# Hybrid layer: two FFNs, attention beside an S5 scan, norms

A Trainium2 kernel in Tile, and a series of changes to it. Each change is traced through the code, then its result is given.

The kernel keeps 256 tokens of width 2048 in `h` and adds to it a half-weighted FFN, a mixer of attention and an S5 scan, and a second half-weighted FFN, then normalises and stores. The weights of the FFNs and projections arrive by DMA as `raw` tiles, are split into `hi` and `lo` F32R parts, and three matmuls per tile pair accumulate in PSUM `mm` banks. `wtiles` calls `tick` after each pair of weight tiles, and `tick` steps the side generators: `prepare` during the first FFN, then `s5_run` and `attend_all` during the projections. Short-lived and medium-lived tiles share the 49 slots of tag `wk`, and PSUM is divided into 4 `mm`, 2 `tp` and 2 `sd` banks. Tracked reads and writes order the engines, and slots of a tag are handed out in the order in which the code first writes its tiles.

## The inputs

The reference program's inputs, by name, type and shape:

~~~text
x: float32 [1, 256, 2048]
ffn1_norm: float32 [1, 2048]
ffn1_w1: float32 [1, 2048, 5632]
ffn1_w3: float32 [1, 2048, 5632]
ffn1_w2: float32 [1, 5632, 2048]
mix_norm: float32 [1, 2048]
w_in: float32 [1, 2048, 3608]
cmp_pe_k: float32 [1, 32, 128]
cmp_w1_k: float32 [1, 4096, 128]
cmp_b1_k: float32 [1, 128]
cmp_w2_k: float32 [1, 128, 128]
cmp_pe_v: float32 [1, 32, 128]
cmp_w1_v: float32 [1, 4096, 128]
cmp_b1_v: float32 [1, 128]
cmp_w2_v: float32 [1, 128, 128]
rel_bias: float32 [32, 8]
ssm_lam_re: float32 [1, 64, 64]
ssm_lam_im: float32 [1, 64, 64]
ssm_log_step: float32 [1, 64]
ssm_b_re: float32 [1, 64, 64, 16]
ssm_b_im: float32 [1, 64, 64, 16]
ssm_c_re: float32 [1, 64, 16, 64]
ssm_c_im: float32 [1, 64, 16, 64]
ssm_d: float32 [1, 1024]
glu_w: float32 [1, 1024, 1024]
glu_b: float32 [1, 1024]
w_out: float32 [1, 2048, 2048]
ffn2_norm: float32 [1, 2048]
ffn2_w1: float32 [1, 2048, 5632]
ffn2_w3: float32 [1, 2048, 5632]
ffn2_w2: float32 [1, 5632, 2048]
final_norm: float32 [2048]
~~~

## The kernel

This version passes the check below.

~~~python
import math
from contextlib import ExitStack
import numpy as np
import concourse.bass as bass
from concourse import mybir
F32 = mybir.dt.float32
F32R = mybir.dt.float32r
I32 = mybir.dt.int32
AF = mybir.ActivationFunctionType
ALU = mybir.AluOpType
AX = mybir.AxisListType
PSUM = bass.MemoryType.PSUM
D = 2048
KT = D // 128
FF = 5632
T = 256
NT = 2
H = 8
HG = 4
DH = 128
NC = 15
NB = 32
EPS = 1e-6
NEG = -1e30
WMAX = 536
SCALE = DH ** -0.5
GELU_C = math.sqrt(2.0 / math.pi)
C_ID, C_SEL, C_EVEN, C_HALF, C_ROW, C_END = 0, 128, 160, 162, 164, 172
def _consts():
    p = np.arange(128)
    c = np.zeros((128, C_END), np.float32)
    c[:, C_ID:C_ID + 128] = np.eye(128)
    c[:, C_SEL:C_SEL + 32] = (p[:, None] % 32) == np.arange(32)
    c[:, C_EVEN] = (p // 16) % 2 == 0
    c[:, C_EVEN + 1] = (p // 16) % 2 == 1
    c[:, C_HALF] = p < 64
    c[:, C_HALF + 1] = p >= 64
    c[:, C_ROW:C_ROW + 8] = (p[:, None] // 16) == np.arange(8)
    dist = np.arange(256)
    large = 16 + (np.log(np.maximum(dist, 1) / 16.0) / math.log(8.0) * 16).astype(np.int64)
    bucket = np.where(dist < 16, dist, np.minimum(large, NB - 1))
    hot = np.zeros((NB, 384), np.float32)
    hot[bucket, 127 + dist] = 1.0
    return c, hot
def hymba_layer(tc, x, ffn1_norm, ffn1_w1, ffn1_w3, ffn1_w2, mix_norm, w_in,
                cmp_pe_k, cmp_w1_k, cmp_b1_k, cmp_w2_k, cmp_pe_v, cmp_w1_v, cmp_b1_v, cmp_w2_v,
                rel_bias, lam_re, lam_im, log_step, b_re, b_im, c_re, c_im, ssm_d, glu_w, glu_b,
                w_out, ffn2_norm, ffn2_w1, ffn2_w3, ffn2_w2, final_norm, consts, hot, out):
    nc = tc.nc
    V, S, G, PE, SP = nc.vector, nc.scalar, nc.gpsimd, nc.tensor, nc.sync
    ctx = ExitStack()
    cp = ctx.enter_context(tc.tile_pool(name="const", bufs=1))
    xp = ctx.enter_context(tc.tile_pool(name="xt", bufs=4))
    wp = ctx.enter_context(tc.tile_pool(name="w", bufs=3))
    sp = ctx.enter_context(tc.tile_pool(name="work", bufs=49))
    pp = ctx.enter_context(tc.tile_pool(name="psum", bufs=1, space=PSUM))
    def mm_tile():
        return pp.tile([128, 512], F32, name="mm", tag="mm", bufs=4)
    def tp_tile():
        return pp.tile([128, 512], F32, name="tp", tag="tp", bufs=2)
    def sd_tile():
        return pp.tile([128, 512], F32, name="sd", tag="sd", bufs=2)
    def work(shape, dtype=F32):
        return sp.tile(shape, dtype, name="wk", tag="wk")
    def small(shape, name, bufs=1):
        return cp.tile(shape, F32, name=name, tag=name, bufs=bufs)
    cst = cp.tile([128, C_END], F32, name="cst")
    h = cp.tile([128, NT, D], F32, name="h")
    xr = x[0].rearrange("(t p) d -> p t d", p=128)
    SP.dma_start(cst, consts)
    ident = cst[:, C_ID:C_ID + 128]
    def load_x(n):
        SP.dma_start(h[:, :, n * 512:(n + 1) * 512], xr[:, :, n * 512:(n + 1) * 512])
    par = cp.tile([128, 66], F32, name="par")
    P_D, P_GB, P_B1 = 48, 56, 64
    def load_rows(c0, *srcs):
        rows = work([128, 128])
        n = 0
        for src, k in srcs:
            SP.dma_start(rows[n:n + k, :], src[0].rearrange("(r c) -> r c", c=128))
            n += k
        ps = tp_tile()
        PE.transpose(ps[:, :n], rows[:n, :], ident[:n, :n])
        V.tensor_copy(par[:, c0:c0 + n], ps[:, :n])
    def split(hi, lo, src, scale=1.0):
        S.activation(hi, src, AF.Copy if isinstance(scale, float) else AF.Identity, scale=scale)
        V.scalar_tensor_tensor(lo, src, scale, hi.bitcast(F32), op0=ALU.mult, op1=ALU.subtract)
    sides = []
    rate = {}
    def tick():
        for g in list(sides):
            for _ in range(rate.get(g, 1)):
                if g in sides and next(g, sides) is sides:
                    sides.remove(g)
    def drain(*gens):
        while any(g in sides for g in gens):
            tick()
    def wload(src, n):
        kq = src.shape[0] // 128
        raw = wp.tile([128, 2, WMAX], F32, name="raw", tag="raw", bufs=5)
        SP.dma_start(raw[:, :kq, :n], src.rearrange("(k p) n -> p k n", p=128))
        return raw
    ahead = []
    def wtiles(w, c0, n, k0=0, k1=None):
        k1 = w.shape[0] // 128 if k1 is None else k1
        for kb in range(k0, k1, 2):
            raw = ahead.pop(0) if ahead else wload(w[kb * 128:(kb + 2) * 128, c0:c0 + n], n)
            hi = wp.tile([128, 2, WMAX], F32R, name="whi", tag="whi")
            lo = wp.tile([128, 2, WMAX], F32R, name="wlo", tag="wlo")
            split(hi[:, :, :n], lo[:, :, :n], raw[:, :, :n])
            for i in range(2):
                yield kb + i, hi, lo, i
            tick()
    def gemm_rows(xs, w, c0, n, k0=0, k1=None, first=0, stop=None):
        k1 = w.shape[0] // 128 if k1 is None else k1
        ps = [mm_tile() for _ in range(NT)]
        for kt, hi, lo, i in wtiles(w, c0, n, k0, k1):
            xh, xl = xs(kt)
            for tt in range(NT):
                t = slice(tt * 128, tt * 128 + 128)
                o = ps[tt][:, :n]
                PE.matmul(o, xh[:, t], hi[:, i, :n], start=kt == k0, stop=False)
                PE.matmul(o, xh[:, t], lo[:, i, :n], start=False, stop=False)
                PE.matmul(o, xl[:, t], hi[:, i, :n], start=False, stop=kt == k1 - 1)
        return ps
    def cols_step(ps, xs, kt, hi, lo, i, subs, last):
        xh, xl = xs(kt)
        for q, c in enumerate(subs):
            o = ps[q // 2][:, (q % 2) * 256:(q % 2) * 256 + 256]
            wh, wl = hi[:, i, c:c + 128], lo[:, i, c:c + 128]
            PE.matmul(o, wh, xh, start=kt == 0 and q % 2 == 0, stop=False, skip_group_check=True)
            PE.matmul(o, wl, xh, start=False, stop=False, skip_group_check=True)
            PE.matmul(o, wh, xl, start=False, stop=last, skip_group_check=True)
    def gemm_cols(xs, w, c0):
        ps = [mm_tile() for _ in range(2)]
        last = w.shape[0] // 128 - 1
        for kt, hi, lo, i in wtiles(w, c0, 512):
            cols_step(ps, xs, kt, hi, lo, i, (0, 128, 256, 384), kt == last)
        return ps
    class Norm:
        def __init__(self, gain):
            self.gain = gain
            self.ssq = small([128, NT, 4], "ssq", bufs=2)
            self.x = []
        def square(self, n):
            for tt in range(NT):
                junk = work([128, 512])
                S.activation(junk, h[:, tt, n * 512:(n + 1) * 512], AF.Square, accum_out=self.ssq[:, tt, n:n + 1])
        def cols(self, n):
            xh = xp.tile([128, 4, T], F32R, name="xh", tag="xh")
            xl = xp.tile([128, 4, T], F32R, name="xl", tag="xl")
            for kp in range(2):
                ps = tp_tile().rearrange("p (k t) -> p k t", k=2)
                for k in range(2):
                    kt = 4 * n + 2 * kp + k
                    for tt in range(NT):
                        PE.transpose(ps[:, k, tt * 128:tt * 128 + 128], h[:, tt, kt * 128:kt * 128 + 128], ident)
                for k in range(2):
                    g = self.gain * 16 + 4 * n + 2 * kp + k
                    split(xh[:, 2 * kp + k, :], xl[:, 2 * kp + k, :], ps[:, k, :], par[:, g:g + 1])
            self.x.append((xh, xl))
            self.square(n)
        def __call__(self, kt):
            xh, xl = self.x[kt // 4]
            return xh[:, kt % 4, :], xl[:, kt % 4, :]
        def rstd(self):
            ms = small([128, NT], "ms", bufs=2)
            y = small([128, NT], "rstd", bufs=3)
            t = small([128, NT], "nt", bufs=2)
            V.tensor_reduce(ms, self.ssq, axis=AX.X, op=ALU.add)
            V.tensor_scalar(ms, ms, 1.0 / D, EPS, ALU.mult, ALU.add)
            V.tensor_scalar(t.bitcast(I32), ms.bitcast(I32), 1, None, ALU.logical_shift_right)
            V.tensor_scalar(y.bitcast(I32), t.bitcast(I32), -1, 0x5F3759DF, ALU.mult, ALU.add)
            for _ in range(3):
                V.tensor_tensor(t, y, y, ALU.mult)
                V.tensor_tensor(t, t, ms, ALU.mult)
                V.tensor_scalar(t, t, -0.5, 1.5, ALU.mult, ALU.add)
                V.tensor_tensor(y, y, t, ALU.mult)
            return y
    def ffn(w1, w3, w2, xs, rstd, done):
        def down(c, ht, ns):
            for n in ns:
                ps = gemm_rows(lambda kt: (ht[kt // 2 % 2][0][:, kt % 2, :], ht[kt // 2 % 2][1][:, kt % 2, :]),
                               w2, n * 512, 512, 4 * c, 4 * c + 4)
                for tt in range(NT):
                    o = h[:, tt, n * 512:(n + 1) * 512]
                    V.scalar_tensor_tensor(o, ps[tt], 0.5, o, op0=ALU.mult, op1=ALU.add)
                if c == FF // 512 - 1:
                    done(n)
        prev = None
        for c in range(FF // 512 + 1):
            if c < FF // 512:
                ps1 = gemm_rows(xs, w1, c * 512, 512)
                gates = []
                for tt in range(NT):
                    sl = work([128, 512])
                    S.activation(sl, ps1[tt], AF.Silu, scale=rstd[:, tt:tt + 1])
                    gates.append(sl)
                ps3 = gemm_rows(xs, w3, c * 512, 512)
                for tt in range(NT):
                    V.scalar_tensor_tensor(gates[tt], ps3[tt], rstd[:, tt:tt + 1], gates[tt],
                                           op0=ALU.mult, op1=ALU.mult)
            if prev is not None:
                down(c - 1, prev, (0, 1) if c < FF // 512 else (0, 1, 2, 3))
            if c < FF // 512:
                ht = []
                for kp in range(2):
                    ps = tp_tile().rearrange("p (k t) -> p k t", k=2)
                    for k in range(2):
                        for tt in range(NT):
                            f = (2 * kp + k) * 128
                            PE.transpose(ps[:, k, tt * 128:tt * 128 + 128], gates[tt][:, f:f + 128], ident)
                    hh, hl = work([128, 2, T], F32R), work([128, 2, T], F32R)
                    split(hh, hl, ps)
                    ht.append((hh, hl))
                if prev is not None:
                    down(c - 1, prev, (2, 3))
                prev = ht
    class S5:
        pass
    s5 = S5()
    PI2 = 2.0 * math.pi
    C1 = 6.28125
    C2 = float((np.array([PI2 - C1], np.float32).view(np.int32) & np.int32(-4096)).view(np.float32)[0])
    C3 = PI2 - C1 - C2
    MAGIC = 12582912.0
    def exp_poly(o, z, shape):
        zc, k, r, e = (work(shape) for _ in range(4))
        V.tensor_scalar(zc, z, -87.0, 88.0, ALU.max, ALU.min)
        V.tensor_scalar(k, zc, 1.4426950408889634, MAGIC, ALU.mult, ALU.add)
        V.tensor_scalar(k, k, -MAGIC, None, ALU.add)
        V.scalar_tensor_tensor(r, k, -0.693359375, zc, op0=ALU.mult, op1=ALU.add)
        V.scalar_tensor_tensor(r, k, 2.12194440054690583e-4, r, op0=ALU.mult, op1=ALU.add)
        V.tensor_scalar(e, r, 1.0 / 5040, 1.0 / 720, ALU.mult, ALU.add)
        for f in (120.0, 24.0, 6.0, 2.0, 1.0, 1.0):
            V.tensor_tensor(e, e, r, ALU.mult)
            V.tensor_scalar(e, e, 1.0 / f, None, ALU.add)
        ki = sp.tile(shape, I32, name="wk", tag="wk")
        V.tensor_scalar(k, k, 127.0, None, ALU.add)
        V.tensor_copy(ki, k)
        V.tensor_scalar(ki, ki, 23, None, ALU.logical_shift_left)
        V.tensor_tensor(o, e, ki.bitcast(F32), ALU.mult)
    def s5_prepare():
        J = [32, 128]
        lre, lim = work(J), work(J)
        ls = work([32, 2])
        SP.dma_start(lre, lam_re[0].rearrange("(j g) p -> j (g p)", g=2))
        SP.dma_start(lim, lam_im[0].rearrange("(j g) p -> j (g p)", g=2))
        SP.dma_start(ls, log_step[0].rearrange("(j g) -> j g", g=2))
        br = [work([128, 32, 16]) for _ in range(2)]
        SP.dma_start(br[0], b_re[0].rearrange("(j g) p h -> (g p) j h", g=2))
        SP.dma_start(br[1], b_im[0].rearrange("(j g) p h -> (g p) j h", g=2))
        cn = [work([128, 8, 64]) for _ in range(2)]
        SP.dma_start(cn[0], c_re[0].rearrange("(i g) h p -> (g h) i p", g=8))
        SP.dma_start(cn[1], c_im[0].rearrange("(i g) h p -> (g h) i p", g=8))
        yield
        st = work([32, 2])
        exp_poly(st, ls, [32, 2])
        stb = st[:, :, None].to_broadcast([32, 2, 64])
        v3 = lambda a: a.rearrange("j (g p) -> j g p", g=2)
        q = [work(J) for _ in range(7)]
        F_RE, F_IM, A_RE, A_IM, RHO2, COS, SIN = q
        z, th = work(J), work(J)
        V.tensor_tensor(v3(z), v3(lre), stb, ALU.mult)
        V.tensor_tensor(v3(th), v3(lim), stb, ALU.mult)
        yield
        mag = work(J)
        exp_poly(mag, z, J)
        yield
        k, r = work(J), work(J)
        V.tensor_scalar(k, th, 1.0 / PI2, MAGIC, ALU.mult, ALU.add)
        V.tensor_scalar(k, k, -MAGIC, None, ALU.add)
        V.scalar_tensor_tensor(r, k, -C1, th, op0=ALU.mult, op1=ALU.add)
        V.scalar_tensor_tensor(r, k, -C2, r, op0=ALU.mult, op1=ALU.add)
        V.scalar_tensor_tensor(r, k, -C3, r, op0=ALU.mult, op1=ALU.add)
        V.tensor_scalar(r, r, -3.1415925, 3.1415925, ALU.max, ALU.min)
        sn, sh, cs = work(J), work(J), work(J)
        S.activation(sn, r, AF.Sin)
        S.activation(sh, r, AF.Sin, scale=0.5)
        V.tensor_tensor(cs, sh, sh, ALU.mult)
        V.tensor_scalar(cs, cs, -2.0, 1.0, ALU.mult, ALU.add)
        V.tensor_tensor(A_RE, mag, cs, ALU.mult)
        V.tensor_tensor(A_IM, mag, sn, ALU.mult)
        V.tensor_tensor(RHO2, mag, mag, ALU.mult)
        V.scalar_tensor_tensor(SIN, sn, 2.0, cs, op0=ALU.mult, op1=ALU.mult)
        V.tensor_tensor(COS, sn, sn, ALU.mult)
        V.tensor_scalar(COS, COS, -2.0, 1.0, ALU.mult, ALU.add)
        yield
        den, nr, t1 = work(J), work(J), work(J)
        V.tensor_tensor(den, lre, lre, ALU.mult)
        V.tensor_tensor(t1, lim, lim, ALU.mult)
        V.tensor_tensor(den, den, t1, ALU.add)
        V.reciprocal(den, den)
        V.tensor_scalar(nr, A_RE, -1.0, None, ALU.add)
        V.tensor_tensor(F_RE, nr, lre, ALU.mult)
        V.tensor_tensor(t1, A_IM, lim, ALU.mult)
        V.tensor_tensor(F_RE, F_RE, t1, ALU.add)
        V.tensor_tensor(F_RE, F_RE, den, ALU.mult)
        V.tensor_tensor(F_IM, A_IM, lre, ALU.mult)
        V.tensor_tensor(t1, nr, lim, ALU.mult)
        V.tensor_tensor(F_IM, F_IM, t1, ALU.subtract)
        V.tensor_tensor(F_IM, F_IM, den, ALU.mult)
        ps = tp_tile()
        for i in range(7):
            PE.transpose(ps[:, i * 32:i * 32 + 32], q[i], ident[:32, :32])
        s5.q = q2 = cp.tile([128, 7, 32], F32, name="s5q")
        V.tensor_copy(q2, ps[:, :224].rearrange("p (i j) -> p i j", i=7))
        fre, fim, are, aim, s5.rho2, e_re, e_im = (q2[:, i, :] for i in range(7))
        yield
        def cmul(o_re, o_im, a, b, shape):
            for o, (p, q), op in ((o_re, (0, 1), ALU.subtract), (o_im, (1, 0), ALU.add)):
                t = work(shape)
                V.tensor_tensor(o, a[0], b[p], ALU.mult)
                V.tensor_tensor(t, a[1], b[q], ALU.mult)
                V.tensor_tensor(o, o, t, op)
                yield
        def powers(n, e):
            tab = [work([128, n, 32]), work([128, n, 32])]
            G.memset(tab[0][:, 0, :], 1.0)
            G.memset(tab[1][:, 0, :], 0.0)
            m = 1
            while m < n:
                eb = [a[:, None, :].to_broadcast([128, m, 32]) for a in e]
                yield from cmul(tab[0][:, m:2 * m, :], tab[1][:, m:2 * m, :], [t[:, 0:m, :] for t in tab], eb, [128, m, 32])
                e2 = [work([128, 32]), work([128, 32])]
                yield from cmul(e2[0], e2[1], e, e, [128, 32])
                e = e2
                m *= 2
            return tab, e
        s5.fine, e16 = yield from powers(16, [e_re, e_im])
        s5.coarse, _ = yield from powers(8, e16)
        bc = lambda a: a[:, :, None].to_broadcast([128, 32, 16])
        bb = [work([128, 32, 16]) for _ in range(2)]
        yield from cmul(bb[0], bb[1], br, [bc(fre), bc(fim)], [128, 32, 16])
        ab = [work([128, 32, 16]) for _ in range(2)]
        yield from cmul(ab[0], ab[1], bb, [bc(are), bc(aim)], [128, 32, 16])
        half = [cst[:, C_HALF:C_HALF + 1], cst[:, C_HALF + 1:C_HALF + 2]]
        ev = [cst[:, C_EVEN:C_EVEN + 1], cst[:, C_EVEN + 1:C_EVEN + 2]]
        s5.bt, s5.c, s5.ca, s5.k0 = [], [], [], []
        for hf in range(2):
            cm = []
            for ri in range(2):
                cx = work([128, 4, 128])
                for g in range(2):
                    V.tensor_scalar(cx[:, :, g * 64:g * 64 + 64], cn[ri][:, hf * 4:hf * 4 + 4, :], ev[g],
                                    1.0 if ri == 0 else -1.0, ALU.mult, ALU.mult)
                ps = tp_tile()
                for i in range(4):
                    PE.transpose(ps[:, i * 128:i * 128 + 128], cx[:, i, :], ident)
                c = work([128, 16, 32])
                V.tensor_copy(c, ps.rearrange("p (j h) -> p j h", j=16))
                cm.append(c)
                yield
            s5.c.append(cm)
            ar, ai = (a[:, hf * 16:hf * 16 + 16][:, :, None].to_broadcast([128, 16, 32]) for a in (are, aim))
            ca = [work([128, 16, 32]) for _ in range(2)]
            for o, (p, q), op in ((ca[0], (0, 1), ALU.add), (ca[1], (1, 0), ALU.subtract)):
                t = work([128, 16, 32])
                V.tensor_tensor(o, cm[p], ar, ALU.mult)
                V.tensor_tensor(t, cm[q], ai, ALU.mult)
                V.tensor_tensor(o, o, t, op)
                yield
            s5.ca.append(ca)
            k0 = work([128, 4, 128])
            G.memset(k0, 0.0)
            for q in (2 * hf, 2 * hf + 1):
                js = slice(8 * q, 8 * q + 8)
                row, bms = [], []
                for ri in range(2):
                    bm = work([128, 4, 2, 2, 32])
                    for tap, src in enumerate((ab, bb)):
                        for g in range(2):
                            V.tensor_scalar(bm[:, :, tap, :, g * 16:g * 16 + 16],
                                            src[ri][:, js, :].rearrange("p (a b) h -> p a b h", b=2),
                                            half[g], None, ALU.mult)
                    ps = tp_tile()
                    for i in range(4):
                        PE.transpose(ps[:, i * 128:i * 128 + 128], bm[:, i].rearrange("p a b h -> p (a b h)"), ident)
                    bt = work([128, 4, 128])
                    V.tensor_copy(bt, ps.rearrange("p (i s) -> p i s", i=4))
                    row.append(bt)
                    bms.append(bm)
                    yield
                s5.bt.append(row)
                ps = tp_tile()[:, :256].rearrange("p (i c) -> p i c", i=2)
                for i in range(2):
                    for j in range(4):
                        for ri in range(2):
                            PE.matmul(ps[32 * j:32 * j + 32, i, 32 * j:32 * j + 32], bms[ri][:, 2 * i + j // 2, 1, j % 2, :],
                                      cm[ri][:, 8 * (q % 2) + 4 * i + j, :], start=ri == 0, stop=ri == 1,
                                      tile_position=(0, 32 * j))
                for j in range(4):
                    p = slice(32 * j, 32 * j + 32)
                    V.tensor_copy(k0[p, 2 * (q % 2):2 * (q % 2) + 2, p], ps[p, :, p])
                yield
            s5.k0.append(k0)
        s5.tab = []
        for i in range(8):
            yield from s5_table(i)
    def s5_table(i):
        js = slice(4 * i, 4 * i + 4)
        f = [a[:, :, js].rearrange("p n j -> p j n")[:, :, None, :].to_broadcast([128, 4, 8, 16]) for a in s5.fine]
        g = [a[:, :, js].rearrange("p m j -> p j m")[:, :, :, None].to_broadcast([128, 4, 8, 16]) for a in s5.coarse]
        cs, sn = work([128, 4, 128]), work([128, 4, 128])
        for o, p, q, op in ((cs, 0, 1, ALU.subtract), (sn, 1, 0, ALU.add)):
            t = work([128, 4, 128])
            V.tensor_tensor(o.rearrange("p j (m n) -> p j m n", m=8), f[0], g[p], ALU.mult)
            V.tensor_tensor(t.rearrange("p j (m n) -> p j m n", m=8), f[1], g[q], ALU.mult)
            yield
            V.tensor_tensor(o, o, t, op)
        yield
        s5.tab.append((cs, sn))
    att = S5()
    def bias_prepare():
        rb, ht = work([NB, H]), work([NB, 384])
        SP.dma_start(rb, rel_bias)
        SP.dma_start(ht, hot)
        ps = tp_tile()
        PE.matmul(ps[:H, :384], rb, ht, start=True, stop=True)
        rv = work([H, 384])
        V.tensor_copy(rv, ps[:H, :384])
        V.memset(rv[:, :127], NEG)
        scr = tc.dram_tile([H, 384], F32, name="t5")
        SP.dma_start(scr, rv)
        att.scr = scr
    def bias_load():
        att.bias = []
        for g in range(4):
            b = work([128, 2, 256])
            src = bass.AP(tensor=att.scr.tensor, offset=att.scr.offset + 2 * g * 384, ap=[[1, 128], [384, 2], [1, 256]])
            SP.dma_start(b, src)
            att.bias.append(b)
        cb = cp.tile([128, NT, H, 16], F32, name="cbias")
        cm = cp.tile([128, NT, H, 16], F32, name="cmask")
        G.memset(cb, NEG)
        for hh in range(H):
            b = att.bias[hh // 2][:, hh % 2, :]
            S.activation(cb[:, 1, hh, 0:15], b[:, 224::-16], AF.Copy)
            S.activation(cb[:, 0, hh, 0:7], b[:, 96::-16], AF.Copy)
            if hh % 4 == 3:
                yield
        V.tensor_scalar(cm, cb, -1e29, None, ALU.is_ge)
        att.cb, att.cm = cb, cm
    def prepare():
        for _ in range(24):
            yield
        yield from s5_prepare()
        bias_prepare()
    n1 = Norm(0)
    for n in range(4):
        load_x(n)
        if n == 0:
            load_rows(0, (ffn1_norm, 16))
        if n < 2:
            ahead += [wload(ffn1_w1[0][kb * 128:(kb + 2) * 128, :512], 512) for kb in (4 * n, 4 * n + 2)]
        n1.cols(n)
    load_rows(16, (mix_norm, 16), (ffn2_norm, 16), (ssm_d, 8), (glu_b, 8), (cmp_b1_k, 1), (cmp_b1_v, 1))
    nm = Norm(1)
    prep = prepare()
    sides.append(prep)
    ffn(ffn1_w1[0], ffn1_w3[0], ffn1_w2[0], n1, n1.rstd(), nm.cols)
    drain(prep)
    rs = nm.rstd()
    win = w_in[0]
    ones = cp.tile([128, 128], F32, name="ones")
    G.memset(ones, 1.0)
    ps = tp_tile()
    for tt in range(NT):
        dg = work([128, 128])
        V.tensor_scalar(dg, ident, rs[:, tt:tt + 1], None, ALU.mult)
        PE.matmul(ps[:, tt * 128:tt * 128 + 128], ones, dg, start=True, stop=True)
    rb = work([128, 2, T])
    V.tensor_copy(rb[:, 0, :], ps[:, :T])
    V.tensor_scalar(rb[:, 1, :], ps[:, :T], SCALE, None, ALU.mult)
    def rb2(i):
        return rb[:, i:i + 1, :].to_broadcast([128, 2, T])
    def p2(a):
        return a.rearrange("p (k t) -> p k t", k=2)
    up = cp.tile([128, 2, 2, 128], F32, name="upad")
    G.memset(up, 0.0)
    xs5 = cp.tile([128, 2, 4, 129], F32, name="xs5")
    G.memset(xs5[:, :, :, 0:1], 0.0)
    rho = cp.tile([128, 4, 128], F32, name="rho")
    G.memset(rho, 0.0)
    ut = []
    hs = []
    def s5_tile(i):
        u = ut[i // 2][:, i % 2, :]
        uv = u.rearrange("p (c r) -> p r c", r=2)
        cs, sn = s5.tab[i]
        for j in range(4):
            for tap in range(2):
                r = 64 * tap + 32 * (j % 2)
                S.activation(up[r:r + 32, j // 2, j % 2, :], uv[32 * j:32 * j + 32, tap, :], AF.Copy)
        a, b, c, d = (work([128, 4, 128]) for _ in range(4))
        for ri, (o, p) in enumerate(((a, d), (c, b))):
            ps = sd_tile()
            for hf in range(2):
                PE.matmul(ps[:, hf * 256:hf * 256 + 256], s5.bt[i // 2][ri][:, 2 * (i % 2) + hf, :],
                          up[:, hf].rearrange("p a c -> p (a c)"), start=True, stop=True)
            v = ps.rearrange("p (j c) -> p j c", j=4)
            V.tensor_tensor(o, v, cs, ALU.mult)
            V.tensor_tensor(p, v, sn, ALU.mult)
            yield
        V.tensor_tensor(a, a, b, ALU.add)
        V.tensor_tensor(c, c, d, ALU.subtract)
        S.activation(rho[:, :, 1:128], s5.rho2[:, 4 * i:4 * i + 4][:, :, None].to_broadcast([128, 4, 127]), AF.Copy)
        for o, v in ((b, a), (d, c)):
            V.tensor_tensor_scan(*(q.rearrange("p j c -> p (j c)") for q in (o, rho, v)), 0.0, ALU.mult, ALU.add)
        yield
        V.tensor_tensor(a, b, cs, ALU.mult)
        V.tensor_tensor(c, d, sn, ALU.mult)
        V.tensor_tensor(xs5[:, 0, :, 1:129], a, c, ALU.subtract)
        yield
        V.tensor_tensor(b, b, sn, ALU.mult)
        V.tensor_tensor(d, d, cs, ALU.mult)
        V.tensor_tensor(xs5[:, 1, :, 1:129], b, d, ALU.add)
        yield
        y = tp_tile()[:, :256].rearrange("p (r c) -> p r c", r=2)
        PE.matmul(y[:, 0, :], s5.k0[i // 4][:, i % 4, :], uv[:, 0, :], start=True, stop=False, skip_group_check=True)
        for r, m in ((0, s5.ca), (1, s5.c)):
            for ri in range(2):
                for j in range(4):
                    PE.matmul(y[32 * j:32 * j + 32, r, :], m[i // 4][ri][:, 4 * (i % 4) + j, :],
                              xs5[:, ri, j, r:r + 128], start=False, stop=r == 1 and ri == 1, skip_group_check=True,
                              tile_position=(0, 32 * j))
        V.scalar_tensor_tensor(uv, uv, par[:, P_D + i:P_D + i + 1], y, op0=ALU.mult, op1=ALU.add)
        if i % 2:
            yield
            o = ut[i // 2]
            gelu2(o, o, [128, 2, T])
            hh, hl = work([128, 2, T], F32R), work([128, 2, T], F32R)
            split(hh, hl, o, 0.5)
            hs.append((hh, hl))
    def s5_run():
        for i in range(8):
            while len(ut) <= i // 2:
                yield
            yield from s5_tile(i)
    def gelu2(o, y, shape):
        t = work(shape)
        S.activation(t, y, AF.Square, scale=math.sqrt(0.044715 * GELU_C))
        V.scalar_tensor_tensor(t, t, GELU_C, y, op0=ALU.add, op1=ALU.mult)
        S.activation(t, t, AF.Tanh)
        V.scalar_tensor_tensor(o, t, 1.0, y, op0=ALU.add, op1=ALU.mult)
    def compress(kc, pe, w1, b1):
        pr = work([32, 128])
        SP.dma_start(pr, pe[0])
        ps = tp_tile()
        PE.transpose(ps[:, :32], pr, ident[:32, :32])
        pt = work([128, 32])
        V.tensor_copy(pt, ps[:, :32])
        hid = sd_tile()[:, :128]
        kx = [work([128, 16, 32]) for _ in range(2)]
        for q in range(2):
            G.memset(kx[q][:, :, 30:32], 0.0)
            for g in range(2):
                kw = bass.AP(tensor=kc.tensor, offset=kc.offset + g * T + 16 * q, ap=[list(kc.ap[0]), [1, 16], [16, 15]])
                V.tensor_tensor(kx[q][:, :, g * 15:g * 15 + 15], kw,
                                pt[:, 16 * q:16 * q + 16][:, :, None].to_broadcast([128, 16, 15]), ALU.add)
        yield
        for lb in range(0, 32, 8):
            raw = wp.tile([128, 2, WMAX], F32, name="raw", tag="raw", bufs=5).rearrange("p a n -> p (a n)")
            SP.dma_start(raw[:, :1024].rearrange("p (l n) -> p l n", n=128),
                         w1[0][lb * 128:(lb + 8) * 128, :].rearrange("(l p) n -> p l n", p=128))
            for l in range(lb, lb + 8):
                p = slice(32 * (l % 4), 32 * (l % 4) + 32)
                PE.matmul(hid[p, :], kx[l // 16][:, l % 16, :], raw[:, (l - lb) * 128:(l - lb) * 128 + 128],
                          start=l < 4, stop=l >= 28, tile_position=(0, 32 * (l % 4)))
            yield
        hp = work([128, 128])
        V.tensor_copy(hp, hid)
        ps = tp_tile()
        PE.matmul(ps[:, :32], hp, cst[:, C_SEL:C_SEL + 32], start=True, stop=True)
        xh = work([128, 30])
        S.activation(xh, ps[:, :30], AF.Identity, bias=b1)
        gelu2(xh, xh, [128, 30])
        return xh
    def compress_all():
        while not kcv:
            yield
        hk = yield from compress(kcv[0], cmp_pe_k, cmp_w1_k, par[:, P_B1:P_B1 + 1])
        hv = yield from compress(kcv[1], cmp_pe_v, cmp_w1_v, par[:, P_B1 + 1:P_B1 + 2])
        w2k, w2v = work([128, 128]), work([128, 128])
        SP.dma_start(w2k, cmp_w2_k[0])
        SP.dma_start(w2v, cmp_w2_v[0])
        ps = tp_tile()
        PE.matmul(ps[:, :30], w2k, hk, start=True, stop=True)
        G.memset(kcb, 0.0)
        V.tensor_scalar(kcb[:, :, 0:15], ps[:, :30].rearrange("p (g c) -> p g c", g=2), 0.5, None, ALU.mult)
        for g in range(2):
            yield
            hx = work([128, 8, 16])
            G.memset(hx, 0.0)
            V.tensor_scalar(hx[:, :, 0:15], hv[:, None, g * 15:g * 15 + 15].to_broadcast([128, 8, 15]), 0.5, None, ALU.mult)
            ps = tp_tile()
            PE.matmul(ps[:, :128], hx.rearrange("p a c -> p (a c)"), w2v, start=True, stop=True)
            m = [work([128, 4, 128]) for _ in range(2)]
            for b in range(8):
                V.tensor_scalar(m[b // 4][:, b % 4, :], ps[:, :128], cst[:, C_ROW + b:C_ROW + b + 1], None, ALU.mult)
            vcb.append(m)
    kcv, vcb, qts = [], [], {}
    kcb = cp.tile([128, 2, 16], F32, name="kcb")
    kk, vv = [], []
    gl = cp.tile([128, NT, 24], F32, name="gl")
    gv = gl.rearrange("p t (h b) -> p t h b", b=3)
    def attend(g):
        while g not in qts:
            yield
        qt = qts[g]
        def qs(hh, tt):
            return qt[hh // 2][:, hh % 2, tt * 128:tt * 128 + 128]
        hs4 = slice(g * HG, g * HG + HG)
        sc = [small([128, NT, HG, 16], "sc%d" % i) for i in range(2)]
        red = [small([128, NT, HG], "red%d" % i) for i in range(2)]
        def bc(a):
            return a[:, :, :, None].to_broadcast([128, NT, HG, 15])
        pc = tp_tile()[:, :128].rearrange("p (t h c) -> p t h c", t=NT, h=HG)
        for tt in range(NT):
            for hh in range(HG):
                PE.matmul(pc[:, tt, hh, :], qs(hh, tt), kcb[:, g, :], start=True, stop=True)
        s0, p0 = sc[0][:, :, :, 0:15], sc[1][:, :, :, 0:15]
        G.memset(sc[1], 0.0)
        V.tensor_tensor(s0, pc[:, :, :, 0:15], att.cb[:, :, hs4, 0:15], ALU.add)
        V.tensor_reduce(red[0], s0, axis=AX.X, op=ALU.max)
        V.tensor_tensor(s0, s0, bc(red[0]), ALU.subtract)
        S.activation(s0, s0, AF.Exp)
        V.tensor_tensor(s0, s0, att.cm[:, :, hs4, 0:15], ALU.mult)
        V.tensor_reduce(red[0], s0, axis=AX.X, op=ALU.add)
        V.tensor_scalar(red[0], red[0], 1e-30, None, ALU.max)
        V.reciprocal(red[0], red[0])
        V.tensor_tensor(red[0], red[0], gv[:, :, hs4, 0], ALU.mult)
        V.tensor_tensor(p0, s0, bc(red[0]), ALU.mult)
        ps = tp_tile()
        PE.transpose(ps[:, :128], sc[1].rearrange("p t h c -> p (t h c)"), ident)
        pct = work([128, 128])
        S.activation(pct, ps[:, :128], AF.Copy)
        yield
        xh = xp.tile([128, 4, T], F32R, name="xh", tag="xh")
        xl = xp.tile([128, 4, T], F32R, name="xl", tag="xl")
        for tt in range(NT):
            nk = 128 * (tt + 1)
            pr, sm, mx = [], small([128, HG, 2], "sm", bufs=2), small([128, HG, 2], "mx", bufs=2)
            for hh in range(HG):
                ps = tp_tile()[:, :2 * nk].rearrange("p (b s) -> p b s", b=2)
                PE.matmul(ps, qs(hh, tt), kk[g][:, :, :nk], start=True, stop=True)
                s = work([128, 2, 256])[:, :, :nk]
                bias = att.bias[(g * HG + hh) // 2][:, hh % 2, nk - 1::-1]
                for b in range(2):
                    V.tensor_tensor_reduce(s[:, b, :], ps[:, b, :], bias, 1.0, -3e38, ALU.add, ALU.max, mx[:, hh, b:b + 1])
                V.tensor_scalar(mx[:, hh, :], mx[:, hh, :], -1.0, None, ALU.mult)
                for b in range(2):
                    S.activation(s[:, b, :], s[:, b, :], AF.Exp, bias=mx[:, hh, b:b + 1], accum_out=sm[:, hh, b:b + 1])
                pr.append(s)
                yield
            V.tensor_scalar(sm, sm, 1e-30, None, ALU.max)
            V.reciprocal(sm, sm)
            V.tensor_tensor(sm, sm, gv[:, tt, hs4, 1:3], ALU.mult)
            for hh in range(HG):
                for b in range(2):
                    S.activation(pr[hh][:, b, :], pr[hh][:, b, :], AF.Copy, scale=sm[:, hh, b:b + 1])
            po = sd_tile()
            for b in range(2):
                for st in range(tt + 1):
                    ps = tp_tile()
                    for hh in range(HG):
                        PE.transpose(ps[:, hh * 128:hh * 128 + 128], pr[hh][:, b, st * 128:st * 128 + 128], ident)
                    pt = work([128, 512])
                    S.activation(pt, ps, AF.Copy)
                    PE.matmul(po, vv[b][:, st, g * 128:g * 128 + 128], pt, start=b == 0 and st == 0, stop=False,
                              skip_group_check=True)
                    yield
            for hh in range(HG):
                m = tt * HG + hh
                PE.matmul(po[:, hh * 128:hh * 128 + 128], vcb[g][m // 4][:, m % 4, :], pct, start=False, stop=hh == HG - 1,
                          skip_group_check=True)
            o = (slice(None), slice(None), slice(tt * 128, tt * 128 + 128))
            split(xh[o], xl[o], po.rearrange("p (k t) -> p k t", k=HG))
            yield
        mix[g] = xh, xl
    def attend_all():
        yield from compress_all()
        yield from bias_load()
        for g in range(2):
            yield from attend(g)
    mix = {}
    scan, attn = s5_run(), attend_all()
    sides.extend((scan, attn))
    def project(c0, r):
        outs = []
        ps = gemm_cols(nm, win, c0)
        for b in range(2):
            o = work([128, 2, T])
            V.tensor_tensor(o, p2(ps[b]), rb2(r), ALU.mult)
            outs.append(o)
        return outs
    ut.extend(project(2584, 0))
    ut.extend(project(2584 + 512, 0))
    nrs = small([128, NT], "nrs")
    V.tensor_scalar(nrs, rs, -1.0, None, ALU.mult)
    def rows_step(os, split_banks, xs, kt, wh, wl):
        xh, xl = xs(kt)
        for tt, o in enumerate(os):
            t = slice(tt * 128, tt * 128 + 128)
            PE.matmul(o, xh[:, t], wh, start=kt == 0 and (split_banks == 1 or tt == 0), stop=False, skip_group_check=True)
            PE.matmul(o, xh[:, t], wl, start=False, stop=False, skip_group_check=True)
            PE.matmul(o, xl[:, t], wh, start=False, stop=kt == KT - 1, skip_group_check=True)
    for br in range(2):
        if br:
            kcv.extend(project(1024, 0))
        n = 280 if br else 256
        pk = mm_tile()
        pv = [mm_tile() for _ in range(NT)] if br else [mm_tile().rearrange("p (t n) -> p t n", t=2)] * 2
        for kt, hi, lo, i in wtiles(win, 1536 + 512 * br, 256 + n):
            cols_step([pk], nm, kt, hi, lo, i, (0, 128), kt == KT - 1)
            rows_step([p[:, :n] if br else p[:, t] for t, p in enumerate(pv)], br, nm, kt,
                      hi[:, i, 256:256 + n], lo[:, i, 256:256 + n])
        if not br:
            kk.extend(work([128, 2, T]) for _ in range(2))
        vv.append(work([128, 2, 256]))
        for g in range(2):
            V.tensor_tensor(kk[g][:, br, :], pk[:, g * 256:g * 256 + 256], rb[:, 0, :], ALU.mult)
        for t, p in enumerate(pv):
            S.activation(vv[br][:, t, :], p[:, :256] if br else p[:, t], AF.Identity, scale=rs[:, t:t + 1])
            if br:
                S.activation(gl[:, t, :], p[:, 256:280], AF.Exp, scale=nrs[:, t:t + 1])
    V.tensor_scalar(gl, gl, 1.0, None, ALU.add)
    V.reciprocal(gl, gl)
    for g in range(2):
        qts[g] = project(512 * g, 1)
    rate[attn] = 2
    drain(scan)
    hb = cp.tile([128, 8], F32, name="hb")
    V.tensor_scalar(hb, par[:, P_GB:P_GB + 8], 0.5, None, ALU.mult)
    gx = lambda kt: (hs[kt // 2][0][:, kt % 2, :], hs[kt // 2][1][:, kt % 2, :])
    sx = []
    for n in range(2):
        ps = gemm_cols(gx, glu_w[0], 512 * n)
        xh = xp.tile([128, 4, T], F32R, name="xh", tag="xh")
        xl = xp.tile([128, 4, T], F32R, name="xl", tag="xl")
        for b in range(2):
            tg = work([128, 2, T])
            for k in range(2):
                kt = 4 * n + 2 * b + k
                S.activation(tg[:, k, :], ps[b][:, k * 256:k * 256 + 256], AF.Tanh, bias=hb[:, kt:kt + 1], scale=0.5)
            V.scalar_tensor_tensor(tg, tg, 1.0, ut[2 * n + b], op0=ALU.add, op1=ALU.mult)
            split(xh[:, 2 * b:2 * b + 2, :], xl[:, 2 * b:2 * b + 2, :], tg, 0.25)
        sx.append((xh, xl))
    mix[2], mix[3] = sx
    mx_ = lambda kt: (mix[kt // 4][0][:, kt % 4, :], mix[kt // 4][1][:, kt % 4, :])
    n2 = Norm(2)
    for k0 in (8, 0):
        if k0 == 0:
            drain(attn)
        for n in range(4):
            ps = gemm_rows(mx_, w_out[0], n * 512, 512, k0, k0 + 8)
            for tt in range(NT):
                o = h[:, tt, n * 512:(n + 1) * 512]
                V.tensor_tensor(o, ps[tt], o, ALU.add)
            if k0 == 0:
                n2.cols(n)
    nf = Norm(0)
    fg = [work([128, 512]) for _ in range(4)]
    for n in range(4):
        SP.dma_start(fg[n], final_norm[n * 512:(n + 1) * 512].partition_broadcast(128))
    fin = {}
    def finish(n):
        nf.square(n)
        for tt in range(NT):
            o = work([128, 512])
            G.tensor_tensor(o, h[:, tt, n * 512:(n + 1) * 512], fg[n], ALU.mult)
            fin[tt, n] = o
    ffn(ffn2_w1[0], ffn2_w3[0], ffn2_w2[0], n2, n2.rstd(), finish)
    rf = nf.rstd()
    orow = out[0].rearrange("(t p) d -> p t d", p=128)
    for n in range(4):
        for tt in range(NT):
            o = fin[tt, n]
            if (n + tt) % 2:
                S.activation(o, o, AF.Copy, scale=rf[:, tt:tt + 1])
            else:
                V.tensor_scalar(o, o, rf[:, tt:tt + 1], None, ALU.mult)
            SP.dma_start(orow[:, tt, n * 512:(n + 1) * 512], o)
    ctx.close()
_INS = ["x", "ffn1_norm", "ffn1_w1", "ffn1_w3", "ffn1_w2", "mix_norm", "w_in",
        "cmp_pe_k", "cmp_w1_k", "cmp_b1_k", "cmp_w2_k", "cmp_pe_v", "cmp_w1_v", "cmp_b1_v", "cmp_w2_v",
        "rel_bias", "ssm_lam_re", "ssm_lam_im", "ssm_log_step", "ssm_b_re", "ssm_b_im", "ssm_c_re", "ssm_c_im",
        "ssm_d", "glu_w", "glu_b", "w_out", "ffn2_norm", "ffn2_w1", "ffn2_w3", "ffn2_w2", "final_norm"]
def kernel(**inputs):
    import concourse.bacc as bacc
    import concourse.tile as tile
    from concourse.bass_utils import run_bass_kernel_spmd
    nc = bacc.Bacc("TRN2", target_bir_lowering=False, num_devices=1)
    c, hot = _consts()
    arrays = {f"in_{n}_dram": np.ascontiguousarray(inputs[n]) for n in _INS}
    arrays["in_consts_dram"], arrays["in_hot_dram"] = c, hot
    args = [nc.dram_tensor(n, a.shape, mybir.dt.from_np(a.dtype), kind="ExternalInput").ap() for n, a in arrays.items()]
    args.append(nc.dram_tensor("out_0_dram", (1, T, D), F32, kind="ExternalOutput").ap())
    with tile.TileContext(nc) as tc:
        hymba_layer(tc, *args)
    r = run_bass_kernel_spmd(nc, [arrays], core_ids=[0])
    return r.results[0]["out_0_dram"]
~~~

## The check

Each version is built for the chip and then run in the instruction-level simulator with its race detector on. The run must end, and the outputs must be finite and agree with the reference within bounds. A version can fail by a data race (a PSUM bank conflict among them), a semaphore race, a deadlock, NaN or inf, wrong values, a read of memory that it has not written, or a refusal by the build. The simulator fills memory that was never written with NaN and refuses most reads of bytes that still belong to an earlier tile. Tile gives a tile its slot at its first write; tiles of one tag take their slots in the order in which the code first writes them, while other ready work may be reordered; a deadlock over slots is found when the kernel is built.

## Change 1, to the kernel above

~~~diff
--- before.py
+++ after.py
@@ -104,7 +104,7 @@
     def wtiles(w, c0, n, k0=0, k1=None):
         k1 = w.shape[0] // 128 if k1 is None else k1
         for kb in range(k0, k1, 2):
-            raw = ahead.pop(0) if ahead else wload(w[kb * 128:(kb + 2) * 128, c0:c0 + n], n)
+            raw = wload(w[kb * 128:(kb + 2) * 128, c0:c0 + n], n)
             hi = wp.tile([128, 2, WMAX], F32R, name="whi", tag="whi")
             lo = wp.tile([128, 2, WMAX], F32R, name="wlo", tag="wlo")
             split(hi[:, :, :n], lo[:, :, :n], raw[:, :, :n])
@@ -171,7 +171,7 @@
             V.tensor_scalar(ms, ms, 1.0 / D, EPS, ALU.mult, ALU.add)
             V.tensor_scalar(t.bitcast(I32), ms.bitcast(I32), 1, None, ALU.logical_shift_right)
             V.tensor_scalar(y.bitcast(I32), t.bitcast(I32), -1, 0x5F3759DF, ALU.mult, ALU.add)
-            for _ in range(3):
+            for _ in range(4):
                 V.tensor_tensor(t, y, y, ALU.mult)
                 V.tensor_tensor(t, t, ms, ALU.mult)
                 V.tensor_scalar(t, t, -0.5, 1.5, ALU.mult, ALU.add)
~~~

This change makes `wtiles` load every `raw` tile itself instead of first taking those queued in `ahead`, and raises the Newton iterations in `rstd` from three to four. Two things are to be checked: whether the four `raw` tiles that `ahead` still loads give back their slots with no reader, and whether the `rstd` result after four iterations still agrees with the reference.

At `n` 0 and 1 the code puts four `raw` tiles into `ahead`, for `kb` 0, 2, 4 and 6. Each has one accessor, the DMA in `wload`. A slot returns when all accessors of its tile have finished, and the Python list holds nothing on the chip. Tag `raw` has 5 slots: the first load of `wtiles` takes the fifth, and the next ones take those that the four DMAs release. `wtiles` fetches the same rows and columns again, so `split` reads fully written tiles.

The loop body turns a relative error e of `y` into about 1.5e². The seed from 0x5F3759DF is off by at most 3.5 percent. The Trainium skill (VectorE: DVE Perf Modes) says integers pass through fp32, exact only below 2^24, which adds some 1e-5. The errors then run 1.8e-3, 5e-6 and 4e-11, so three rounds already reach fp32 rounding. A fourth stays at the same fixed point, 1/sqrt(`ms`), and writes `t` and `y` in place without asking for a tile.

Verdict: it passes the check.

Result: the version passed the check.

## Change 2, to the kernel above

~~~diff
--- before.py
+++ after.py
@@ -142,8 +142,8 @@
             self.gain = gain
             self.ssq = small([128, NT, 4], "ssq", bufs=2)
             self.x = []
-        def square(self, n):
-            for tt in range(NT):
+        def square(self, n, tts=(0, 1)):
+            for tt in tts:
                 junk = work([128, 512])
                 S.activation(junk, h[:, tt, n * 512:(n + 1) * 512], AF.Square, accum_out=self.ssq[:, tt, n:n + 1])
         def cols(self, n):
@@ -163,29 +163,48 @@
         def __call__(self, kt):
             xh, xl = self.x[kt // 4]
             return xh[:, kt % 4, :], xl[:, kt % 4, :]
-        def rstd(self):
-            ms = small([128, NT], "ms", bufs=2)
-            y = small([128, NT], "rstd", bufs=3)
-            t = small([128, NT], "nt", bufs=2)
-            V.tensor_reduce(ms, self.ssq, axis=AX.X, op=ALU.add)
+        def rstd(self, tts=(0, 1)):
+            n = len(tts)
+            ms, t, y = (small([128, NT], k, bufs=b)[:, :n] for k, b in (("ms", 2), ("nt", 2), ("rstd", 4)))
+            V.tensor_reduce(ms, self.ssq[:, tts[0]:tts[0] + n, :], axis=AX.X, op=ALU.add)
             V.tensor_scalar(ms, ms, 1.0 / D, EPS, ALU.mult, ALU.add)
             V.tensor_scalar(t.bitcast(I32), ms.bitcast(I32), 1, None, ALU.logical_shift_right)
             V.tensor_scalar(y.bitcast(I32), t.bitcast(I32), -1, 0x5F3759DF, ALU.mult, ALU.add)
             for _ in range(3):
-                V.tensor_tensor(t, y, y, ALU.mult)
-                V.tensor_tensor(t, t, ms, ALU.mult)
+                if n == 1:
+                    V.scalar_tensor_tensor(t, y, y, ms, op0=ALU.mult, op1=ALU.mult)
+                else:
+                    V.tensor_tensor(t, y, y, ALU.mult)
+                    V.tensor_tensor(t, t, ms, ALU.mult)
                 V.tensor_scalar(t, t, -0.5, 1.5, ALU.mult, ALU.add)
                 V.tensor_tensor(y, y, t, ALU.mult)
             return y
-    def ffn(w1, w3, w2, xs, rstd, done):
+    def ffn(w1, w3, w2, xs, rstd, done, by_tokens=False):
+        last = FF // 512 - 1
         def down(c, ht, ns):
+            def hx(kt):
+                a, b = ht[kt // 2 % 2]
+                return a[:, kt % 2, :], b[:, kt % 2, :]
+            def add(n, tt, p):
+                o = h[:, tt, n * 512:(n + 1) * 512]
+                V.scalar_tensor_tensor(o, p, 0.5, o, op0=ALU.mult, op1=ALU.add)
             for n in ns:
-                ps = gemm_rows(lambda kt: (ht[kt // 2 % 2][0][:, kt % 2, :], ht[kt // 2 % 2][1][:, kt % 2, :]),
-                               w2, n * 512, 512, 4 * c, 4 * c + 4)
-                for tt in range(NT):
-                    o = h[:, tt, n * 512:(n + 1) * 512]
-                    V.scalar_tensor_tensor(o, ps[tt], 0.5, o, op0=ALU.mult, op1=ALU.add)
-                if c == FF // 512 - 1:
+                if by_tokens and c == last and n == 3:
+                    ws = list(wtiles(w2, n * 512, 512, 4 * c, 4 * c + 4))
+                    for tt in range(NT):
+                        t = slice(tt * 128, tt * 128 + 128)
+                        p = mm_tile()
+                        for kt, hi, lo, i in ws:
+                            xh, xl = hx(kt)
+                            PE.matmul(p, xh[:, t], hi[:, i, :512], start=kt == 4 * c, stop=False)
+                            PE.matmul(p, xh[:, t], lo[:, i, :512], start=False, stop=False)
+                            PE.matmul(p, xl[:, t], hi[:, i, :512], start=False, stop=kt == 4 * c + 3)
+                        add(n, tt, p)
+                        done(n, (tt,))
+                    continue
+                for tt, p in enumerate(gemm_rows(hx, w2, n * 512, 512, 4 * c, 4 * c + 4)):
+                    add(n, tt, p)
+                if c == last:
                     done(n)
         prev = None
         for c in range(FF // 512 + 1):
@@ -444,7 +463,9 @@
     def prepare():
         for _ in range(24):
             yield
-        yield from s5_prepare()
+        for _ in s5_prepare():
+            yield
+            yield
         bias_prepare()
     n1 = Norm(0)
     for n in range(4):
@@ -501,8 +522,10 @@
             v = ps.rearrange("p (j c) -> p j c", j=4)
             V.tensor_tensor(o, v, cs, ALU.mult)
             V.tensor_tensor(p, v, sn, ALU.mult)
-            yield
+            if ri == 0:
+                yield
         V.tensor_tensor(a, a, b, ALU.add)
+        yield
         V.tensor_tensor(c, c, d, ALU.subtract)
         S.activation(rho[:, :, 1:128], s5.rho2[:, 4 * i:4 * i + 4][:, :, None].to_broadcast([128, 4, 127]), AF.Copy)
         for o, v in ((b, a), (d, c)):
@@ -729,10 +752,12 @@
     for g in range(2):
         qts[g] = project(512 * g, 1)
     rate[attn] = 2
-    drain(scan)
     hb = cp.tile([128, 8], F32, name="hb")
     V.tensor_scalar(hb, par[:, P_GB:P_GB + 8], 0.5, None, ALU.mult)
-    gx = lambda kt: (hs[kt // 2][0][:, kt % 2, :], hs[kt // 2][1][:, kt % 2, :])
+    def gx(kt):
+        while len(hs) <= kt // 2:
+            tick()
+        return hs[kt // 2][0][:, kt % 2, :], hs[kt // 2][1][:, kt % 2, :]
     sx = []
     for n in range(2):
         ps = gemm_cols(gx, glu_w[0], 512 * n)
@@ -764,23 +789,23 @@
     for n in range(4):
         SP.dma_start(fg[n], final_norm[n * 512:(n + 1) * 512].partition_broadcast(128))
     fin = {}
-    def finish(n):
-        nf.square(n)
-        for tt in range(NT):
+    orow = out[0].rearrange("(t p) d -> p t d", p=128)
+    def finish(n, tts=(0, 1)):
+        nf.square(n, tts)
+        for tt in tts:
             o = work([128, 512])
             G.tensor_tensor(o, h[:, tt, n * 512:(n + 1) * 512], fg[n], ALU.mult)
             fin[tt, n] = o
-    ffn(ffn2_w1[0], ffn2_w3[0], ffn2_w2[0], n2, n2.rstd(), finish)
-    rf = nf.rstd()
-    orow = out[0].rearrange("(t p) d -> p t d", p=128)
-    for n in range(4):
-        for tt in range(NT):
-            o = fin[tt, n]
-            if (n + tt) % 2:
-                S.activation(o, o, AF.Copy, scale=rf[:, tt:tt + 1])
-            else:
-                V.tensor_scalar(o, o, rf[:, tt:tt + 1], None, ALU.mult)
-            SP.dma_start(orow[:, tt, n * 512:(n + 1) * 512], o)
+            if n == 3:
+                r = nf.rstd(tts)
+                for m in range(4):
+                    o = fin[tt, m]
+                    if m % 2:
+                        S.activation(o, o, AF.Copy, scale=r)
+                    else:
+                        V.tensor_scalar(o, o, r, None, ALU.mult)
+                    SP.dma_start(orow[:, tt, m * 512:(m + 1) * 512], o)
+    ffn(ffn2_w1[0], ffn2_w3[0], ffn2_w2[0], n2, n2.rstd(), finish, by_tokens=True)
     ctx.close()
 _INS = ["x", "ffn1_norm", "ffn1_w1", "ffn1_w3", "ffn1_w2", "mix_norm", "w_in",
         "cmp_pe_k", "cmp_w1_k", "cmp_b1_k", "cmp_w2_k", "cmp_pe_v", "cmp_w1_v", "cmp_b1_v", "cmp_w2_v",
~~~

This change finishes the last `ffn2_w2` block and the output one token tile at a time, spreads `s5_prepare` over more ticks, moves a yield in `s5_tile`, and lets `gx` wait for `hs`. Two things are to be checked: whether `tick` called from `gx` inside an open accumulation can always advance `scan`, and whether `rstd(tts)` reads only `ssq` columns already complete for that token tile.

From the second `project` to the last lie six loops of eight ticks, 48 in all. `s5_tile` yields five times for even `i` and six for odd, because the moved yield replaces one. `s5_run` thus ends at its 45th step with four `hs` entries, and the `while` in `gx` finds `hs[0]` to `hs[3]` present. A `tick` there would also be sound: `ut` holds four entries, so `s5_run` never idles, and its matmuls write `sd` and `tp` banks. The Trainium skill (PSUM — Partial Sum Buffer) says a first matmul clears bits of its own bank only, so open `mm` groups are untouched.

For `n` 0 to 2, `done(n)` squares both token tiles. For `n` 3 each `tt` runs `add(n, tt, p)`, then `nf.square(n, tts)`, then `nf.rstd(tts)`, which reads `self.ssq[:, tts[0]:tts[0] + n, :]`: one row, four columns, all written earlier and tracked. The fifth `rstd` tile reuses the slot of `n1`, whose readers ended with the first `ffn`. `list(wtiles(...))` keeps two of three `whi` and `wlo` slots.

Verdict: it passes the check.

Result: the version passed the check.

## Change 3, on top of change 2

~~~diff
--- before.py
+++ after.py
@@ -522,10 +522,8 @@
             v = ps.rearrange("p (j c) -> p j c", j=4)
             V.tensor_tensor(o, v, cs, ALU.mult)
             V.tensor_tensor(p, v, sn, ALU.mult)
-            if ri == 0:
-                yield
+            yield
         V.tensor_tensor(a, a, b, ALU.add)
-        yield
         V.tensor_tensor(c, c, d, ALU.subtract)
         S.activation(rho[:, :, 1:128], s5.rho2[:, 4 * i:4 * i + 4][:, :, None].to_broadcast([128, 4, 127]), AF.Copy)
         for o, v in ((b, a), (d, c)):
~~~

This change makes `s5_tile` yield after each of its two `ri` passes and add `b` into `a` after the second yield rather than before it. Two things are to be checked: whether `a`, `b`, `c` and `d` keep their `wk` slots and values across that yield, and whether `s5_run` still delivers each `hs` entry that `gx` waits for.

`a` and `d` are first written in pass `ri` 0, `c` and `b` in pass `ri` 1, and their next accesses stand after the second yield. A slot stays with its tile until the last accessor: the `xs5[:, 0` line for `a` and `c`, the `xs5[:, 1` line for `b` and `d`. What `attn` writes in between goes to tiles of its own. At S5 tile 0 the live `wk` tiles are 34 of S5, `rb`, 2 of `ut` and these four: 41. When `compress` starts there are 35, and `pt` and two `kx` make 38. Both fit in 49. Each `ps` is read before its yield, so one `sd` slot serves it and the other is left for `hid` or `po`.

An even tile yields after `ri` 0, `ri` 1, the scans and both `xs5` lines, five times; an odd one yields once more. That is 44 yields and 45 steps, the same as in the version it starts from. The six loops from the second `project` onward give 48 ticks, so all four `hs` entries exist before `gx` is first called.

Verdict: it passes the check.

Result: the version passed the check.

## Change 4, to the kernel above

~~~diff
--- before.py
+++ after.py
@@ -492,21 +492,27 @@
             for tap in range(2):
                 r = 64 * tap + 32 * (j % 2)
                 S.activation(up[r:r + 32, j // 2, j % 2, :], uv[32 * j:32 * j + 32, tap, :], AF.Copy)
-        a, b, c, d = (work([128, 4, 128]) for _ in range(4))
-        for ri, (o, p) in enumerate(((a, d), (c, b))):
+        vs = []
+        for ri in range(2):
             ps = sd_tile()
             for hf in range(2):
                 PE.matmul(ps[:, hf * 256:hf * 256 + 256], s5.bt[i // 2][ri][:, 2 * (i % 2) + hf, :],
                           up[:, hf].rearrange("p a c -> p (a c)"), start=True, stop=True)
-            v = ps.rearrange("p (j c) -> p j c", j=4)
-            V.tensor_tensor(o, v, cs, ALU.mult)
-            V.tensor_tensor(p, v, sn, ALU.mult)
-            yield
+            vs.append(ps.rearrange("p (j c) -> p j c", j=4))
+        yield
+        a, b, c, d = (work([128, 4, 128]) for _ in range(4))
+        V.tensor_tensor(a, vs[0], cs, ALU.mult)
+        V.tensor_tensor(b, vs[1], sn, ALU.mult)
         V.tensor_tensor(a, a, b, ALU.add)
+        yield
+        V.tensor_tensor(c, vs[1], cs, ALU.mult)
+        V.tensor_tensor(d, vs[0], sn, ALU.mult)
         V.tensor_tensor(c, c, d, ALU.subtract)
-        S.activation(rho[:, :, 1:128], s5.rho2[:, 4 * i:4 * i + 4][:, :, None].to_broadcast([128, 4, 127]), AF.Copy)
+        yield
         for o, v in ((b, a), (d, c)):
-            V.tensor_tensor_scan(*(q.rearrange("p j c -> p (j c)") for q in (o, rho, v)), 0.0, ALU.mult, ALU.add)
+            for j in range(4):
+                rho = s5.rho2[:, 4 * i + j:4 * i + j + 1].to_broadcast([128, 128])
+                V.tensor_tensor_scan(o[:, j, :], rho, v[:, j, :], 0.0, ALU.mult, ALU.add)
         yield
         V.tensor_tensor(a, b, cs, ALU.mult)
         V.tensor_tensor(c, d, sn, ALU.mult)
~~~

This change makes `s5_tile` compute both `sd` products before its multiplies, holding them in `vs` across yields, and scan each `j` separately with a broadcast of `s5.rho2`. Two things are to be checked: whether four scans started from 0.0 equal the single scan over the zero-columned `rho`, and whether both `vs` tiles can get `sd` slots while `hid` or `po` needs one.

`rho` has zero in column 0 of every `j`, so the single scan computes 0 times the old state plus `v` there and restarts. A separate scan from 0.0 computes 0 times `s5.rho2` plus the same `v`, and later columns use the same factor. The scans agree.

Tag `sd` has 2 slots. An even tile now takes six steps and an odd one seven, so tile 4 starts at step 27 of `s5_run`: 24 ticks through `project(1024, 0)`, then the third tick of the `br` 1 loop. On the second tick `compress` wrote `hid`, taking one slot. On the third, `vs[0]` takes the other and the matmul for `vs[1]` has none.

`hid` is freed by `V.tensor_copy(hp, hid)` of tick 6, and `vs[0]` by `V.tensor_tensor(d, vs[0], sn, ALU.mult)` of tick 5. `hp` and `d` are `wk` tiles first written after `b` of tick 4, and `wk` slots go in code order. `b` reads `vs[1]`, which waits for `hid` or `vs[0]`. The circle closes; `vv[1]` and the `kx` tiles of the second `compress` are also behind `b`, so `mm`, `whi` and `raw` fill up too.

Verdict: it deadlocks.

Result: the version deadlocked.

~~~text
DeadlockException: Deadlock detected!
Tile sc1_8806 (needed by I-8818, InstMemset from kernel.py::629) is waiting for a slot of tag 'sc1' (without tag= or offset=, a tile's tag is its name) of pool 'const' (bufs=1); all of that tag's slots are held by sc1_8308.
Tile sd_7564 (needed by I-7565, InstMatmult from kernel.py::499) is waiting for a slot of tag 'sd' (without tag= or offset=, a tile's tag is its name) of pool 'psum' (bufs=2); all of that tag's slots are held by sd_7446, sd_7561.
Tile mm_8268 (needed by I-8276, InstMatmult from kernel.py::131) is waiting for a slot of tag 'mm' (without tag= or offset=, a tile's tag is its name) of pool 'psum' (bufs=4); all of that tag's slots are held by mm_7405, mm_7406, mm_7826, mm_7827.
[cut]
~~~

## Change 5, on top of change 2

~~~diff
--- before.py
+++ after.py
@@ -463,9 +463,7 @@
     def prepare():
         for _ in range(24):
             yield
-        for _ in s5_prepare():
-            yield
-            yield
+        yield from s5_prepare()
         bias_prepare()
     n1 = Norm(0)
     for n in range(4):
~~~

This change lets `prepare` run `s5_prepare` with one yield per step instead of two, so its work falls in fewer ticks of the first `ffn`. Two things are to be checked: whether the `wk` tiles it keeps fit in 49 slots beside `gates`, `ht` and the `junk` tiles, and whether `s5.tab` and `att.scr` are written before `s5_tile` and `bias_load` read them.

`s5_prepare` has 81 yields, so `prepare` yields 105 times and ends on tick 106. The first `ffn` gives 264: 16 for the first block, 24 for each of the next ten and 8 for the final `down`. The most `wk` tiles are live in `s5_table(7)`: `s5.bt` 8, `s5.c` 4, `s5.ca` 4, `s5.k0` 2, `s5.fine` 2, `s5.coarse` 2, seven finished pairs 14, and `cs`, `sn`, `t`, which is 39. `ffn` adds at most 8: the old `ht` 4 with `gates` 2 and one new pair, or both sets of `ht` once `gates` are read. The sum is 47. The `junk` tiles of `nm.cols` come only in the final `down`, beside 34 S5 tiles and 4 of `ht`.

`drain(prep)` stands after `ffn` and before `sides.extend((scan, attn))`. By then `s5.tab` holds eight pairs, and `bias_prepare` has issued `SP.dma_start(scr, rv)` and set `att.scr`. The loads in `bias_load` read that DRAM tile, and the tracked dependence makes them wait for its write.

Verdict: it passes the check.

Result: the version passed the check.
